# A change to a kernel

A Trainium2 kernel in Tile. Each change is traced through the code before it is run; then its result is given, and at the end why.

## The inputs

From the reference program:

~~~python
D_MODEL = 1024
BATCH = 1
SEQ = 1024
DEPTH = 2
DEC_BATCH = 8
DEC_SEQ = 4
PAST_LEN = 2048
PAGE_SIZE = 128
N_EVEN = (DEPTH + 1) // 2
N_ODD = DEPTH // 2
A_HEADS = 4
A_QK_DIM = 64
A_V_DIM = 2 * A_QK_DIM
A_Q_W = A_HEADS * 2 * A_QK_DIM
A_V_W = A_HEADS * A_V_DIM
B_CH = 512
CONV_W = 31
EVEN_IN = 2 * A_Q_W + A_V_W + 2 * B_CH
EVEN_MIX = A_V_W + B_CH
C_WIDTH = D_MODEL
GROUP_CH = 16
N_GROUPS = C_WIDTH // GROUP_CH
STATE_P = 64
D_FF = 4 * D_MODEL
Q_BLOCK = 128
RMS_EPS = 1e-6
SUBLN_EPS = 1e-5
LN_EPS = 1e-5
DT_MIN = 1e-3
DT_MAX = 1e-1
kernel_name = "hybrid_diffattn_conformer_s5_step"
_first_inputs = setup_inputs
_narrow_inputs = setup_inputs
~~~

The reference program's inputs, by name, type and shape:

~~~text
x_prompt: float32 [1, 1024, 1024]
x_sample: float32 [8, 4, 1024]
cache_k: float32 [1, 160, 128, 4, 2, 64]
cache_v: float32 [1, 160, 128, 4, 128]
page_table: int32 [8, 16]
state_conv: float32 [1, 8, 30, 512]
state_ssm_re: float32 [1, 8, 64, 64]
state_ssm_im: float32 [1, 8, 64, 64]
g_mix_pre: float32 [2, 1024]
g_mix_post: float32 [2, 1024]
g_ffn_pre: float32 [2, 1024]
g_ffn_post: float32 [2, 1024]
w_in_even: float32 [1, 1024, 2560]
lambda_qk: float32 [1, 4, 64]
subln_g: float32 [1, 128]
conv_w: float32 [1, 31, 512]
conv_b: float32 [1, 512]
conv_ln_g: float32 [1, 512]
conv_ln_b: float32 [1, 512]
w_out_even: float32 [1, 1024, 1024]
w_in_odd: float32 [1, 1024, 1024]
ssm_a_re: float32 [1, 64, 64]
ssm_a_im: float32 [1, 64, 64]
ssm_b_re: float32 [1, 64, 64, 16]
ssm_b_im: float32 [1, 64, 64, 16]
ssm_c_re: float32 [1, 64, 16, 64]
ssm_c_im: float32 [1, 64, 16, 64]
ssm_d: float32 [1, 1024]
ssm_log_dt: float32 [1, 64]
w_gate_odd: float32 [1, 1024, 1024]
w_out_odd: float32 [1, 1024, 1024]
w_ffn_up: float32 [2, 1024, 4096]
w_ffn_down: float32 [2, 4096, 1024]
~~~

## The kernel

This version passes the check below. Parts that the changes do not touch are left out, as marked.

~~~python
import math
from contextlib import ExitStack
import concourse.bass as bass
import concourse.tile as tile
from concourse import mybir
from concourse._compat import with_exitstack
F32 = mybir.dt.float32
F32R = mybir.dt.float32r
BF16 = mybir.dt.bfloat16
I32 = mybir.dt.int32
AF = mybir.ActivationFunctionType
ALU = mybir.AluOpType
AX = mybir.AxisListType
P = 128
D = 1024
KT = D // P
NP = 1024
NS = 32
T = NP + NS
CH = 352
NCH = T // CH
T2 = T // 2
DFF = 4096
NSLAB = 48
NH = 5
NB = 4
PW, RT = 7.0, 0.9
XA = ()
TR = 1.0
HP, YV, PE, EP = (0, 2), (7,), 14.0, ((1, 1), (2, 1))
def chunk(c):
    return slice(c * CH, (c + 1) * CH)
def blocks(c):
    out = []
    t = c * CH
    while t < (c + 1) * CH:
        lim = min((c + 1) * CH, NP if t < NP else T)
        n = min(P, lim - t)
        out.append((t, n))
        t += n
    return out
class Step:
    def __init__(self, ctx, tc, a, o):
        self.tc, self.nc, self.a, self.o = tc, tc.nc, a, o
        self.slabs = ctx.enter_context(tc.tile_pool(name="slabs", bufs=NSLAB))
        self.cst = ctx.enter_context(tc.tile_pool(name="cst", bufs=1))
        self.half = ctx.enter_context(tc.tile_pool(name="half", bufs=2))
        self.dram = ctx.enter_context(tc.tile_pool(name="dram", bufs=1, space=bass.MemoryType.DRAM))
        self.n = 0
        self.bg = []
        self.pre = {}
        self.vn = T
    def psum(self):
        st = ExitStack()
        self.ps = st.enter_context(self.tc.tile_pool(name=self.nm("ps"), bufs=8,
                                                     space=bass.MemoryType.PSUM))
        return st
    def nm(self, s):
        self.n += 1
        return f"{s}_{self.n}"
    def S(self, name, dt=F32):
        return self.slabs.tile([P, T], dt, tag="slab", name=self.nm(name))
    def H(self, name, dt=F32):
        return self.half.tile([P, CH], dt, tag="h", bufs=NH, name=self.nm(name))
    def PS(self, name, dt=F32):
        return self.ps.tile([P, 512], dt, tag="ps", name=self.nm(name))
    def C(self, shape, name, dt=F32):
        return self.cst.tile(shape, dt, tag=name, name=name)
    def V(self, n):
        if self.vn + n > T:
            self.vs, self.vn = self.S("keep"), 0
        v = self.vs[:, self.vn:self.vn + n]
        self.vn += n
        return v
    def dma(self, out, in_):
        i = self.nc.sync.dma_start(out, in_)
        self.tc.keep_in_program_order(i)
        self.last_dma = i.ins
        return i
    def bg_add(self, gen, rate):
        self.bg.append([gen, rate, 0.0])
    def pump(self, us):
        for e in list(self.bg):
            e[2] += us * e[1]
            while e[2] > 0:
                try:
                    e[2] -= next(e[0])
                except StopIteration:
                    self.bg.remove(e)
                    break
    def drain(self):
        while self.bg:
            self.pump(1.0)
    def consts(self):
        nc, a = self.nc, self.a
        self.ident = self.C([P, P], "ident")
        nc.gpsimd.memset(self.ident, 0.0)
        nc.gpsimd.affine_select(self.ident, self.ident, pattern=[[-1, P]], compare_op=ALU.not_equal,
                                fill=1.0, base=0, channel_multiplier=1)
        onef = self.S("onef")[:, :P]
        nc.gpsimd.memset(onef, 1.0)
        self.ones = self.C([P, P], "ones", F32R)
        nc.vector.tensor_copy(self.ones, onef)
        self.eps = self.C([P, 1], "eps")
        nc.vector.memset(self.eps, 1e-6)
        self.gain = {}
        for _ in self.gains(["g_mix_pre"]):
            pass
# ... lines 109 to 116 left out
        pt = self.PS("gt")
# ... lines 118 to 122 left out
    def g(self, k, l, i):
        j = l * KT + i
        return self.gain[k][:, j:j + 1]
    def newton(self, out, m):
        nc = self.nc
        nc.scalar.activation(out, m, AF.Abs_reciprocal_sqrt)
        nc.vector.tensor_mul(m, m, out)
        nc.vector.scalar_tensor_tensor(m, m, -0.5, out, op0=ALU.mult, op1=ALU.mult)
        nc.vector.scalar_tensor_tensor(out, m, 1.5, out, op0=ALU.add, op1=ALU.mult)
    def factor_of(self, out, ssq):
        nc = self.nc
        t = self.H("rs_t")[:, :CH]
        nc.scalar.activation(out, ssq, AF.Abs_reciprocal_sqrt, scale=1.0 / D, bias=self.eps)
        nc.scalar.activation(t, out, AF.Square, scale=math.sqrt(0.5 / D))
        nc.vector.scalar_tensor_tensor(t, ssq, 1e-6 * D, t, op0=ALU.add, op1=ALU.mult)
        nc.vector.scalar_tensor_tensor(out, t, -1.5, out, op0=ALU.add, op1=ALU.mult)
    def colsum(self, s, n):
        pt = self.PS("cs")
        self.nc.tensor.matmul(pt[:, :n], self.ones.bitcast(F32), s, start=True, stop=True)
        return pt[:, :n]
    def unit_cols(self, src, m):
        return src[:, m * P:(m + 1) * P].rearrange("(k p) m -> p k m", p=P)
    def wprep(self, src, k, m, eng=None):
        nc = self.nc
        n = k * m
        raw, lo = self.S("wraw"), self.S("wlo", F32R)
        self.dma(raw[:, :n].rearrange("p (k m) -> p k m", k=k), src)
        hi = self.S("whi", F32R)
        nc.scalar.copy(hi[:, :n], raw[:, :n])
        (eng or nc.vector).tensor_sub(lo[:, :n], raw[:, :n], hi[:, :n])
        return tuple(z[:, :n].rearrange("p (k m) -> p k m", k=k) for z in (hi, lo))
    def mm3(self, out, w, x, first, last):
        nc = self.nc
        (wh, wl), (xh, xl) = w, x
        nc.tensor.matmul(out, wh, xh, start=first, stop=False)
        nc.tensor.matmul(out, wh, xl, start=False, stop=False)
        nc.tensor.matmul(out, wl, xh, start=False, stop=last)
    def block(self, w, ms, X, c, pt=None, ks=None):
        first = pt is None
        if first:
            pt = self.PS("mm")
        wh, wl = w
        nk = len(X)
        ks = ks or range(nk)
        for k in ks:
            xh, xl = X[k]
            self.mm3(pt[:, :CH], (wh[:, k, ms], wl[:, k, ms]), (xh[:, chunk(c)], xl[:, chunk(c)]),
                     first and k == ks[0], k == nk - 1)
        return pt if ks[-1] < nk - 1 else pt[:, :CH]
    def split(self, hi, lo, x, scale=None):
        nc = self.nc
        if scale is None:
            nc.scalar.copy(hi, x)
            nc.vector.tensor_sub(lo, x, hi)
        else:
            nc.scalar.activation(hi, x, AF.Copy, scale=scale)
            nc.vector.scalar_tensor_tensor(lo, x, scale, hi, op0=ALU.mult, op1=ALU.subtract)
    def x_load(self, c):
        a = self.a
        xs = []
        for t, n in blocks(c):
            xt = self.S("xt")
            self.dma(xt[:n, :D], a["x_prompt"][0, t:t + n, :] if t < NP else
                     a["x_sample"].rearrange("b t d -> (b t) d")[t - NP:t - NP + n, :])
            xs.append((xt, t, n))
        return xs
    def x_factor(self, xs, c, r):
        nc = self.nc
        cc = self.half.tile([P, 12], F32, tag="pst", bufs=3, name=self.nm("rc"))
# ... lines 192 to 199 left out
        pt = self.PS("rb")
# ... lines 201 to 209 left out
        X, res, gk, l = x
# ... lines 211 to 235 left out
    def ysum(self, y, c, k, s):
        nc = self.nc
        if k == 0:
            nc.scalar.activation(s, y[:, chunk(c)], AF.Square)
        else:
            q = self.H("sq")
            nc.scalar.activation(q, y[:, chunk(c)], AF.Square)
            (nc.vector if k in YV else nc.gpsimd).tensor_add(s, s, q)
    def res_load(self, res, c):
        out = []
        for k0 in range(0, KT, 3):
            n = min(3, KT - k0)
            t = self.S("hres")
            self.dma(t[:, :n * CH].rearrange("p (k t) -> p k t", k=n), res[k0:k0 + n, :, chunk(c)].rearrange("k p t -> p k t"))
            out += [t[:, i * CH:(i + 1) * CH] for i in range(n)]
        return out
    def post(self, y, c, s, gk, l, h, nxt):
        nc = self.nc
        yield PW
# ... lines 255 to 282 left out
    def end(self, y, c, s, gk, l, h):
# ... lines 284 to 288 left out
        def turn(src, i, q):
            t, n = rows[i]
            pt = self.PS("oT")
            for j in range(4):
                nc.tensor.transpose(pt[:n, j * P:(j + 1) * P], src[4 * q + j][:, t:t + n], self.ident)
            return pt[:n, :]
# ... lines 295 to 306 left out
        pt = self.PS("cs")
        m = self.half.tile([P, 12], F32, tag="pst", bufs=3, name=self.nm("rc"))
# ... lines 309 to 318 left out
        for i, q in halves:
# ... lines 320 to 327 left out
            for t0, t1, dst in ((0, NP, o["y_prompt"][0]), (NP, T, o["y_sample"].rearrange("b t d -> (b t) d"))):
                a0, a1 = max(c * CH + t, t0), min(c * CH + t + n, t1)
                if a0 < a1:
                    self.dma(dst[a0 - t0:a1 - t0, 512 * q:512 * q + 512], z[a0 - c * CH - t:a1 - c * CH - t])
    def posts(self, y, product, us, gk, l, res, nxt, early=None):
        hs = [self.res_load(res, c) for c in range(NCH if nxt is None else 1)]
        h = hs.pop(0)
        gen, self.fins = iter(()), []
        for c in range(NCH):
            s = self.H("ssq")
            left = 0.0
            end = self.end(y, c, s, gk, l, h) if nxt is None and c == NCH - 1 else iter(())
            for t in product(c, s):
                left += t * (PW + (9.0 if nxt is not None else PE)) / us
                while left > 0:
                    left -= next(gen, 1e9)
                next(end, None)
            for _ in gen:
                pass
            if nxt is None and c == NCH - 1:
                for _ in end:
                    pass
                return
            if c == NCH - 1:
                self.factor(1)
            h1 = self.res_load(res, c + 1) if nxt is not None and c < NCH - 1 else None
            gen = self.post(y, c, s, gk, l, h, nxt)
            h = h1 or (hs.pop(0) if hs else None)
            if c == 0 and early is not None:
                early()
        self.tail = gen
        self.bg_add(gen, RT)
    def factor(self, n):
        for _ in range(n):
            if self.fins:
                s2, r = self.fins.pop(0)
                self.factor_of(r, self.colsum(s2, CH))
    def chunk_ready(self, c):
        if c == 1:
            self.factor(1)
        elif c == 2:
            for _ in self.tail:
                pass
            self.bg = [e for e in self.bg if e[0] is not self.tail]
            self.factor(1)
    def new(self, X, g, l, sums=False):
        return X, self.S("r"), self.dram.tile([KT, P, T], F32, name=self.nm("res")), g, l, sums
# ... lines 375 to 402 left out
        def part(x):
            o = self.S("op", F32R)
            v = [o[:, 512 * i:512 * i + 512].rearrange("p (k m) -> p k m", k=4) for i in range(2)]
            self.split(v[0], v[1], x)
            return v
# ... lines 408 to 436 left out
    def ffn_seq(self, G):
        seq, f = [], 0
        groups = [G] * ((32 - 4) // G) + [4]
        for u in range(32):
            seq.append(("u", u))
            while u >= NB and u >= f + groups[0] and len(groups) > 1:
                seq += [("d", f, groups[0], j) for j in range(groups[0])]
                f += groups.pop(0)
        while groups:
            seq += [("d", f, groups[0], j) for j in range(groups[0])]
            f += groups.pop(0)
        return seq
    def ffn_prep(self, l, e):
        a = self.a
        if e[0] == "u":
            return self.wprep(self.unit_cols(a["w_ffn_up"][l], e[1]), KT, P)
        f, g, j = e[1:]
        n = D // g
        return self.wprep(a["w_ffn_down"][l][f * P:(f + g) * P, j * n:(j + 1) * n].rearrange(
            "(k p) m -> p k m", p=P), g, n)
    def ffn_early(self, l, G):
        self.pre = {i: self.ffn_prep(l, e) for i, e in enumerate(self.ffn_seq(G)[:NB])}
    def ffn(self, l, X, r, res, nxt, G, early=None):
        nc = self.nc
        seq = self.ffn_seq(G)
        w, self.pre = self.pre, {}
        def prep(i):
            if i < len(seq) and i not in w:
                w[i] = self.ffn_prep(l, seq[i])
        hid = {}
        y = [None] * KT
        last = len(seq) - 4
        def up(i, c):
            u = seq[i][1]
            if c == 0:
                hid[u] = self.S("hh", F32R), self.S("hl", F32R)
            hh, hl = hid[u]
            pt = self.block(w[i], slice(0, P), X, c)
            t1 = self.H("t")
            nc.vector.scalar_tensor_tensor(t1, pt, 0.0, r[:, chunk(c)], op0=ALU.max, op1=ALU.mult)
            nc.scalar.activation(t1, t1, AF.Square)
            self.split(hh[:, chunk(c)], hl[:, chunk(c)], t1)
            self.pump(3.7)
# ... lines 480 to 519 left out
        def product(c, s):
            for k in range(KT):
                pt = self.block(w[last + k // 2], slice((k % 2) * P, (k % 2 + 1) * P), hs, c)
                yc = y[k][:, chunk(c)]
                nc.vector.tensor_add(yc, yc, pt)
                self.ysum(y[k], c, k, s)
                yield 1.85
        self.posts(y, product, 14.8, "g_ffn_post", l, res, nxt, early)
    def ffn_q(self, l, X, r, res, nxt, early=None, beside=None):
        nc = self.nc
        w, self.pre = self.pre, {}
        hd = self.dram.tile([32, P, T], F32, name=self.nm("hid"))
        up_w = self.a["w_ffn_up"][l]
        raws = {}
        slot = [None, 3]
        def raw(u):
            if u < 32:
                raws[u] = [self.S("wq") for _ in range(2)]
                for i in range(2):
                    self.dma(raws[u][i][:, :1024].rearrange("p (k m) -> p k m", k=4),
                             up_w[512 * i:512 * i + 512, u * P:(u + 2) * P].rearrange("(k p) m -> p k m", p=P))
        def up(u, c):
            pt = self.block(w[u], slice(0, P), X, c)
            t1 = self.H("t")
            nc.vector.scalar_tensor_tensor(t1, pt, 0.0, r[:, chunk(c)], op0=ALU.max, op1=ALU.mult)
            if slot[1] == 3:
                slot[:] = self.S("hp"), 0
            h = slot[0][:, chunk(slot[1])]
            slot[1] += 1
            nc.scalar.activation(h, t1, AF.Square)
            self.dma(hd[u][:, chunk(c)], h)
            self.pump(3.7)
        for u in range(NB):
            if u not in w:
                w[u] = self.ffn_prep(l, ("u", u))
        ops = []
        for c in range(NCH):
            self.chunk_ready(c)
            if c == NCH - 1:
                raw(NB)
                steps = self.quads(raws[NB])
            for u in range(NB):
                up(u, c)
                if c == NCH - 1:
                    del w[u]
                    if u:
                        ops.append(next(steps))
        slot[0] = None
        self.drain()
        B = T2
        for k in range(4):
            z = self.T[2][k][:, B:]
            self.split(X[k][0][:, B:], X[k][1][:, B:], z)
            self.T[2][k] = z = None
        both = lambda t: [(z[:, :B], z[:, B:]) for z in t]
        lo, hi = slice(0, B), slice(B, T)
        rhs = [[(h[:, lo], l_[:, lo]) for h, l_ in X[:4]], both(self.T[1]), [(h[:, lo], l_[:, lo]) for h, l_ in X[4:]],
# ... lines 577 to 581 left out
        def prep(i):
            if i < len(seq) and i not in wd:
                wd[i] = self.ffn_prep(l, seq[i])
        def hload(u):
            if u < 32 and u not in hid:
                z = self.S("hr")
                self.dma(z, hd[u])
                hid[u] = self.S("hh", F32R), self.S("hl", F32R)
                self.split(*hid[u], z)
        def ahead():
            prep(0)
            yield
            for u in range(4):
                if u == 2:
                    prep(1)
                hload(u)
                yield
        first, more = True, None
        for u in range(NB, 32, 2):
            hu, hv = self.S("hu"), self.S("hv")
            nxt_ops = []
            if u == 30:
                more = ahead()
            else:
                raw(u + 2)
            nsteps = None
            for p in range(7):
                while len(ops) <= p:
                    ops.append(next(steps))
                wh, wl = ops[p]
                for x in range(2):
                    xs = slice(264 * x, 264 * x + 264)
                    pt = self.PS("mq")[:, :264]
                    for k in range(4):
                        xh, xl = rhs[p][k]
                        self.mm3(pt, (wh[:, k], wl[:, k]), (xh[:, xs], xl[:, xs]), k == 0, k == 3)
                    c0, c1 = slice(264 * x, 264 * x + 264), slice(B + 264 * x, B + 264 * x + 264)
                    if p == 0:
                        nc.scalar.copy(hu[:, c0], pt)
                    elif p == 1:
                        nc.vector.tensor_add(hu[:, c1], hu[:, c0], pt)
                    elif p == 2:
                        nc.vector.tensor_add(hu[:, c0], hu[:, c0], pt)
                    elif p == 3:
                        nc.vector.tensor_add(hv[:, c0], hu[:, c1], pt)
                    elif p == 4:
                        nc.vector.tensor_add(hu[:, c1], hu[:, c1], pt)
                        nc.vector.tensor_add(hv[:, c1], hv[:, c0], pt)
                    elif p == 5:
                        nc.vector.tensor_add(hu[:, c1], hu[:, c1], pt)
                    else:
                        nc.vector.tensor_add(hv[:, c0], hv[:, c0], pt)
                wh = wl = None
                ops[p] = None
                if p == 5:
                    nc.vector.scalar_tensor_tensor(hu, hu, 0.0, r, op0=ALU.max, op1=ALU.mult)
                    nc.scalar.activation(hu, hu, AF.Square)
                    self.dma(hd[u], hu)
                if more is not None:
                    next(more, None)
                elif p >= 0:
                    if nsteps is None:
                        nsteps = self.quads(raws[u + 2])
                        raws.pop(u, None)
                    nxt_ops.append(next(nsteps))
            nc.vector.scalar_tensor_tensor(hv, hv, 0.0, r, op0=ALU.max, op1=ALU.mult)
            nc.scalar.activation(hv, hv, AF.Square)
            self.dma(hd[u + 1], hv)
            ops, steps = nxt_ops, nsteps
        X = rhs = None
        for u in range(4):
            hload(u)
        if beside is not None:
            beside()
        y = [None] * KT
        last = len(seq) - 4
        for i, (_, f, g, j) in enumerate(seq[:last]):
            prep(i + 2)
            hload(f + 4 + j)
            hs = [hid[f + i_] for i_ in range(4)]
            for m in range(2):
                k = 2 * j + m
                if f == 0:
                    y[k] = self.S("y")
                for c in range(NCH):
                    pt = self.block(wd[i], slice(m * P, (m + 1) * P), hs, c)
                    yc = y[k][:, chunk(c)]
                    if f == 0:
                        nc.scalar.copy(yc, pt)
                    else:
                        nc.vector.tensor_add(yc, yc, pt)
                    self.pump(1.84)
            del wd[i]
            if j == 3:
                for i_ in range(4):
                    del hid[f + i_]
        for j in range(4):
            prep(last + j)
        self.drain()
        hs = [hid[28 + i_] for i_ in range(4)]
        def product(c, s):
            for k in range(KT):
                pt = self.block(wd[last + k // 2], slice((k % 2) * P, (k % 2 + 1) * P), hs, c)
                yc = y[k][:, chunk(c)]
                nc.vector.tensor_add(yc, yc, pt)
                self.ysum(y[k], c, k, s)
                yield 1.85
        self.posts(y, product, 14.8, "g_ffn_post", l, res, nxt, early)
    def gemm_prep(self, w):
        wt = {}
        def prep(m):
            if m < 8:
                wt[m] = self.wprep(self.unit_cols(w, m), KT, P)
        prep(0)
        prep(1)
        return wt, prep
    def gemm_post(self, w, Z, gk, l, res, nxt, early=None):
        nc = self.nc
        y = []
        wt, prep = w
        for m in range(4):
            prep(m + 2)
            y.append(self.S("y"))
            for c in range(NCH):
                pt = self.block(wt[m], slice(0, P), Z, c)
                nc.scalar.copy(y[m][:, chunk(c)], pt)
            del wt[m]
        prep(6)
        prep(7)
        for m in range(4, 8):
            y.append(self.S("y"))
        def product(c, s):
            for m in range(4):
                self.ysum(y[m], c, m, s)
            for m in range(4, 8):
                pt = self.block(wt[m], slice(0, P), Z, c)
                nc.scalar.copy(y[m][:, chunk(c)], pt)
                self.ysum(y[m], c, m, s)
                yield 3.7
        self.posts(y, product, 14.8, gk, l, res, nxt, early)
LEADK, LEADV, RKI, RK, RV, SMW = 3, 6, 0.45, 1.4, 1.1, 6.0
NX, FX, LF = 4, (2, 2, 4), 2
K1 = 2
FS, FF = ((0, 1), (0, 2)), (2, 1)
LAM = 0.8 - 0.6 * math.exp(-0.3 * 0)
TH, RC, RE = 24, 1.0, 1.0
KA, SL = 1, 1.0
CV, CN, DL = 0.7, 1.0, 5.0
class Step0(Step):
# ... lines 731 to 782 left out
        pt = self.PS("cp")
# ... lines 784 to 797 left out
    def lam(self):
        nc, lp = self.nc, self.lp
        nc.scalar.activation(lp[:, 2:4], lp[:, 0:2], AF.Exp)
        nc.vector.tensor_sub(lp[:, 4:5], lp[:, 3:4], lp[:, 2:3])
        self.co = self.C([P, 1], "co")
        nc.vector.tensor_scalar(self.co, lp[:, 4:5], -LAM, None, op0=ALU.add)
        self.rowco = self.C([P, 1], "rowco")
        nc.vector.tensor_scalar(lp[:, 5:6], self.co, -1.0, None, op0=ALU.add)
        nc.vector.tensor_scalar(self.rowco, lp[:, 5:6], self.pf[:, 1:2], 1.0, op0=ALU.mult, op1=ALU.add)
# ... lines 807 to 841 left out
    def convs(self, tiles, cd):
        nc = self.nc
        s = None
        for k in range(4):
# ... lines 846 to 857 left out
            a = None
        while not self.projected:
            yield 1.0
        self.bg_add(self.conv_norm(s, cd), CN)
    def conv_out(self, u):
        nc, o = self.nc, self.o
        yield 12.0
        pt = self.PS("cvo")
# ... lines 866 to 871 left out
        pt = self.PS("cvo")
# ... lines 873 to 878 left out
    def rows_rsqrt(self, sq, n, m, r):
        nc = self.nc
        w = CH if n == T else min(n, 512)
        for n0 in range(0, n, w):
            c = slice(n0, n0 + w)
            pt = self.PS("cs")[:, :w]
            nc.tensor.matmul(pt, self.ones.bitcast(F32), sq[:, c], start=True, stop=True)
            nc.scalar.activation(r[:, c], pt, AF.Abs_reciprocal_sqrt, scale=1.0 / m, bias=self.eps5)
            nc.scalar.activation(sq[:, c], r[:, c], AF.Square, scale=math.sqrt(0.5 / m))
# ... lines 888 to 891 left out
    def conv_norm(self, s, cd):
# ... lines 893 to 898 left out
        for c in range(NCH):
            pt = self.PS("cs")
            nc.tensor.matmul(pt[:, :CH], self.ones.bitcast(F32), s[:, chunk(c)], start=True, stop=True)
            nc.scalar.activation(r[:, chunk(c)], pt[:, :CH], AF.Copy, scale=1.0 / 512)
            yield 0.6
# ... lines 904 to 916 left out
        for k in range(4):
            self.dma(cd[k], acc[k])
        self.normed = True
    def out_units(self, half):
        wt = {}
        w = self.a["w_out_even"][0][512 * half:512 * half + 512]
        def prep(p):
            if p < 4 and p not in wt:
                wt[p] = self.wprep(w[:, 256 * p:256 * p + 256].rearrange("(k p) m -> p k m", p=P), 4, 256)
        return wt, prep
    def conv_half(self, cd, y):
        nc = self.nc
        while not self.normed:
            yield 1.0
        wt, prep = self.out_units(1)
        Z = []
        for k in range(4):
            cz = self.S("cz")
            self.dma(cz, cd[k])
            Z.append((self.S("zh", F32R), self.S("zl", F32R)))
            yield 1.0
            self.split(*Z[k], cz)
# ... lines 939 to 948 left out
    def page_numbers(self, i, n):
        with ExitStack() as st:
            st.enter_context(self.tc.issue_after(self.last_dma))
            return self.nc.values_load_multi_w_load_instructions(
                self.pt_sb[0:1, i:i + n], engines=[mybir.EngineType.SP], min_val=0,
                max_val=self.a["cache_k"].shape[1] - 1,
                skip_runtime_bounds_check_because="an entry of the page table is the number of a page")[1]
    def pages(self, x):
        src = self.a["cache_" + x][0].rearrange("n p h c d -> n p (h c d)" if x == "k" else "n p h d -> n p (h d)")
        raw = {}
        def load(i):
            if i < 64:
                g, pr, s = i // 32, i % 32 // 4, i % 4
                raw[i] = self.S("pg")
                for j, v in enumerate(self.page_numbers(16 * (4 * g + s) + 2 * pr, 2)):
                    self.dma(raw[i][:, 512 * j:512 * j + 512], src[bass.ds(v, 1)].rearrange("o p d -> p (o d)"))
        return load, raw
    def decode_k(self, qs, ks):
# ... lines 967 to 969 left out
        def turn(i, j):
# ... lines 971 to 978 left out
            pv = pt.rearrange("p (h t) -> p h t", h=4)
            if j == 0 or not self.projected:
                nc.scalar.copy(tv[:, :, j, :], pv)
            else:
# ... lines 983 to 985 left out
        def strips(sc, g, cols, rhs):
            for h in range(4):
                for s in range(4):
                    nc.tensor.matmul(sc[32 * s:32 * s + 32, cols], qs[:, h, 4 * g + s, :], rhs(s, h), start=h == 0, stop=h == 3)
# ... lines 990 to 995 left out
        for i in range(64):
# ... lines 997 to 1001 left out
            if pr == 0 and s == 0:
                SA, SB = self.S("SA"), self.S("SB")
# ... lines 1004 to 1023 left out
    def decode_v(self, vs, aS):
# ... lines 1025 to 1031 left out
        for i in range(64):
            g, pr, s = i // 32, i % 32 // 4, i % 4
            load(i + LEADV)
            if pr == 0 and s == 0:
# ... lines 1036 to 1038 left out
                O = self.PS("O")
# ... lines 1040 to 1061 left out
    def heads_of(self, ob, g, aS):
        nc = self.nc
        pt = self.PS("oh")
        for h in range(4):
            nc.tensor.transpose(pt[:, h * P:(h + 1) * P], ob[:, h * P:(h + 1) * P], self.ident)
        tm = self.half.tile([P, 4, 4, 4], F32, tag="otm", bufs=1, name=self.nm("otm"))
        for h in range(4):
            q = pt[:, h * P:(h + 1) * P].rearrange("p (s r) -> p s r", s=4)
            nc.scalar.copy(tm[:, h], q[:, :, 8 * h + 4:8 * h + 8])
            nc.vector.tensor_add(aS[:, h, 4 * g:4 * g + 4, :], q[:, :, 8 * h:8 * h + 4], tm[:, h])
    def dec_softmax(self, g, SA, SB):
# ... lines 1073 to 1087 left out
        PT = []
        for q in range(4):
            pt = self.PS("pT")
            for j in range(4):
                kt = 4 * q + j
                S_ = SA if kt < 8 else SB
# ... lines 1094 to 1099 left out
        pt = self.PS("pT")
# ... lines 1101 to 1105 left out
    def head_load(self, h, qd, kd, vd):
        q, v = self.S("q"), self.S("v")
        k = [self.S("k") for _ in range(2)]
        self.dma(q[:, :NP], qd[h, :, :NP])
        for c in range(2):
            for e in range(2):
                self.dma(k[c][64 * e:64 * e + 64, :NP], kd[h, 64 * c:64 * c + 64, :NP])
        vv = v[:, :1024].rearrange("p (i d) -> p i d", i=8)
        self.dma(vv, vd[:NP, h * P:(h + 1) * P].rearrange("(i p) d -> p i d", p=P))
        return q, k, v
    def head_split(self, q, k, v):
        nc = self.nc
        Q, K = [], []
# ... lines 1119 to 1128 left out
    def scores(self, i, qk, st, hs, pc):
        nc = self.nc
        Q, K = qk
# ... lines 1132 to 1135 left out
        def product(c):
            kh, kl = K[c]
            for n0 in range(0, nk, 512):
                w = min(nk - n0, 512)
                wm = max(w, 256)
                sp = self.PS("sp")
                diag = n0 + w == nk
                nc.tensor.matmul(sp[:, :wm], Q[c][:, lq], kh[:, n0:n0 + wm], start=True, stop=False)
                nc.tensor.matmul(sp[:, :wm], Q[c][:, lq], kl[:, n0:n0 + wm], start=False, stop=not diag)
                if diag:
                    nc.tensor.matmul(sp[:, w - P:w], self.identb, self.cmask, start=False, stop=True)
                parts[c].append((sp, n0, w))
        def most(c):
            for x, (sp, n0, w) in enumerate(parts[c]):
                nc.vector.reduce_max(st[:, 2 * c + x:2 * c + x + 1], sp[:, :w], axis=AX.X)
            mx = st[:, 4 + c:5 + c]
            if len(parts[c]) == 2:
                nc.vector.tensor_scalar(mx, st[:, 2 * c:2 * c + 1], st[:, 2 * c + 1:2 * c + 2], -0.125, op0=ALU.max,
                                        op1=ALU.mult)
            else:
                nc.vector.tensor_scalar(mx, st[:, 2 * c:2 * c + 1], -0.125, None, op0=ALU.mult)
        def expo(c):
            if i < 4:
                if c == 0:
                    both[0] = self.S("p")
                p = both[0][:, 512 * c:512 * c + 512]
            else:
                p = self.S("p")
            for x, (sp, n0, w) in enumerate(parts[c]):
                nc.scalar.activation(p[:, n0:n0 + w], sp[:, :w], AF.Exp, bias=st[:, 4 + c:5 + c], scale=0.125,
                                     accum_out=st[:, 6 + 2 * c + x:7 + 2 * c + x])
            pc.append(p)
# ... lines 1168 to 1205 left out
    def values(self, i, W, V, at, hs):
        nc = self.nc
        pt = self.PS("av")
        for e in range(2):
            n = i + e
            for kt in range(n):
                nc.tensor.matmul(pt[:, e * P:(e + 1) * P], W[kt // 4][:, kt % 4, e], V[:, kt], start=kt == 0, stop=kt == n - 1)
        nc.scalar.copy(at[:, (i - 1) * P:(i + 1) * P], pt[:, :256])
        for e in range(2):
            b = i - 1 + e
            nc.scalar.activation(self.H("t")[:, :P], pt[:, e * P:(e + 1) * P], AF.Square, scale=hs[:, b:b + 1],
                                 accum_out=hs[:, 8 + b:9 + b])
# ... lines 1218 to 1226 left out
        for _ in range(3):
# ... lines 1228 to 1237 left out
    def prompt(self, first, qd, kd, vd, at, when, then):
# ... lines 1239 to 1241 left out
        for t in range(len(blk) + 2):
            if t == when:
                then()
            if t < len(blk):
# ... lines 1246 to 1251 left out
                st = self.half.tile([P, 12], F32, tag="pst", bufs=3, name=self.nm("pst"))
# ... lines 1253 to 1261 left out
            if t >= 2:
# ... lines 1263 to 1266 left out
                if i == 7:
                    del hd[h]
                    self.bg_add(self.head_norm(at[h], hs[h]), SL)
    def subln(self, at, n):
        nc = self.nc
        sq, r = self.S("sq"), self.S("sr")
        nc.scalar.activation(sq[:, :n], at[:, :n], AF.Square)
        yield 2.0
        yield from self.rows_rsqrt(sq, n, P, r)
        nc.vector.scalar_tensor_tensor(at[:, :n], at[:, :n], self.subg, r[:, :n], op0=ALU.mult, op1=ALU.mult)
        yield 1.0
    def tokens(self, src, n_tok, put):
        nc = self.nc
        for i in range(9):
            n = P if i < 8 else NS
            pt = self.PS("tok")
            for h in range(4):
                nc.tensor.transpose(pt[:n, h * P:(h + 1) * P], src[h][:, i * P:i * P + n], self.ident)
            st = self.S("tok")
            nc.scalar.copy(st[:n, :512], pt[:n, :])
            put(i, n, st)
            yield 0.5
    def mixer0(self):
# ... lines 1290 to 1293 left out
        def prep(i):
            if i < len(seq) and i not in wt:
                wt[i] = self.wprep(self.unit_cols(win, seq[i]), KT, P)
        xs = {0: self.x_load(0)}
        X = [tuple(self.S(n, F32R) for n in ("xh", "xl")) for _ in range(KT)]
        res = self.dram.tile([KT, P, T], F32, name="res")
        x = X, res, "g_mix_pre", 0
        self.late = []
        r0 = self.V(CH)
# ... lines 1303 to 1306 left out
        for k, _ in enumerate(self.x_rows(xs[0], 0, x, None)):
            if k == K1:
                prep(1)
        qd = self.dram.tile([4, P, T], F32, name="qd")
        kd = self.dram.tile([4, P, T], F32, name="kd")
        vd = self.dram.tile([NP, 512], F32, name="vd")
        cd = self.dram.tile([4, P, T], F32, name="cd")
        aS = self.V(P).rearrange("p (h b t) -> p h b t", h=4, b=8)
        tiles, kv, u = [], [], []
        self.normed = self.projected = self.kready = False
        def part(i, c, pt=None):
# ... lines 1318 to 1322 left out
            d = out[i]
            if pt is None:
                pt = self.block(wt[i], slice(0, P), X, c)
            o = 30 if 12 <= m < 16 else 0
# ... lines 1327 to 1355 left out
        def whole(i):
# ... lines 1357 to 1361 left out
            if m >= 12:
                u.append(d)
                tiles.append(d)
                if m == 15:
                    self.bg_add(self.conv_out(list(u)), 1.0)
            elif m < 4:
                h = m
# ... lines 1369 to 1373 left out
            else:
# ... lines 1375 to 1384 left out
                if m == 7:
                    self.bg_add(self.tokens(list(kv), T, put_k), 1.0)
                    kv.clear()
                elif m == 11:
                    self.bg_add(self.tokens(list(kv), T, put_v), 0.2)
                    kv.clear()
        def put_k(i_, n, st):
            dst = o["new_k_prompt"][0, 0, i_ * P:(i_ + 1) * P].rearrange("t h c d -> t (h c d)") if i_ < 8 \
                else o["new_k_sample"][0].rearrange("b t h c d -> (b t) (h c d)")
            self.dma(dst, st[:n, :512])
        def put_v(i_, n, st):
            if i_ < 8:
                self.dma(o["new_v_prompt"][0, 0, i_ * P:(i_ + 1) * P].rearrange("t h d -> t (h d)"), st[:, :512])
                self.dma(vd[i_ * P:(i_ + 1) * P], st[:, :512])
            else:
                self.dma(o["new_v_sample"][0].rearrange("b t h d -> (b t) (h d)"), st[:n, :512])
                nc.scalar.copy(vS[:NS, :], st[:NS, :512])
        first = []
        ahead = [self.gains(["g_mix_post", "g_ffn_pre", "g_ffn_post"]), self.consts0(), self.conv_state()]
        factors, rs = [], []
        for c in range(NCH):
            rows, pts = iter(()), []
            for i in range(NX):
# ... lines 1408 to 1438 left out
                if (c, i) == (1, 1):
                    for e in ahead:
                        for _ in e:
                            pass
                    self.bg_add(self.convs(tiles, cd), CV)
                if i == LF:
                    for e in self.late:
# ... lines 1446 to 1451 left out
        QB = self.S("QB")[:, :1024]
        nc.gpsimd.memset(QB, 0.0)
        QB = QB.rearrange("p (h b r) -> p h b r", h=4, b=8)
# ... lines 1455 to 1458 left out
        for i in range(NX, 20):
            prep(i + 2)
            if i == NX + 4:
                self.bg_add(self.decode_k(QB, kS), RKI)
            for c in range(NCH):
                part(i, c)
            whole(i)
        first = first[0]
        at = []
        self.lam()
        self.weights, self.ready = [], False
        self.projected = True
        for e in self.bg:
            if e[0].__name__ == "decode_k":
                e[1] = RK
        self.bg_add(self.decode_v(vS, aS), RV)
        u = None
        y = []
        for us_ in self.prompt(first, qd, kd, vd, at, TH, lambda: self.bg_add(self.conv_half(cd, y), RC)):
            self.pump(us_)
        for e in self.bg:
            if e[0].__name__ == "conv_half":
                e[1] = RE
        wt, prep = self.out_units(0)
        prep(0)
        prep(1)
        Z = [None] * 4
        for us_ in self.finish(at, Z):
            self.pump(us_)
        prep(2)
        prep(3)
        self.ffn_early(0, 2)
        self.drain()
        av = aS.rearrange("p h b t -> p (h b t)")
        for _ in self.subln(av, P):
            pass
        for k in range(4):
            self.split(Z[k][0][:, NP:T], Z[k][1][:, NP:T], av[:, NS * k:NS * k + NS])
        X = Z + [(self.S("zh", F32R), self.S("zl", F32R)) for _ in range(4)]
        nxt = self.new(X, "g_ffn_pre", 0)
        def product(c, s):
            for m in range(8):
                pt = self.block(wt[m // 2], slice(m % 2 * P, m % 2 * P + P), Z, c)
                yc = y[m][:, chunk(c)]
                nc.vector.tensor_add(yc, yc, pt)
                self.ysum(y[m], c, m, s)
                yield 1.85
        self.posts(y, product, 14.8, "g_mix_post", 0, res, nxt)
        return nxt
    def finish(self, at, Z):
        nc = self.nc
        for k in range(4):
            while any(e[0].__name__ == "head_norm" for e in self.bg):
                yield 1.0
            Z[k] = (self.S("zh", F32R), self.S("zl", F32R))
            for q in range(2):
                pt = self.PS("aT")
                for j in range(4):
                    c = slice((4 * q + j) * P, (4 * q + j + 1) * P)
                    nc.tensor.transpose(pt[:, j * P:(j + 1) * P], at[k][:, c], self.ident)
                zh, zl = (z[:, 512 * q:512 * q + 512] for z in Z[k])
                nc.scalar.activation(zh, pt, AF.Copy, scale=self.gain_h)
                nc.vector.scalar_tensor_tensor(zl, pt, self.gain_h, zh, op0=ALU.mult, op1=ALU.subtract)
            yield 1.0
LOG2E = 1.4426950408889634
LN2 = math.log(2.0)
MAGIC = 12582912.0
NC5 = 264
NS5 = 8
def head_bits(x, bits):
    if x == 0.0:
        return 0.0
    m, e = math.frexp(x)
    return math.ldexp(math.trunc(m * (1 << bits)) / (1 << bits), e)
class Step5(Step0):
    def q5(self):
        return self.V(32)
    def ts(self, out, x, s1, op0, s2=None, op1=None):
        if op1 is None:
            self.nc.vector.tensor_scalar(out, x, s1, None, op0=op0)
        else:
            self.nc.vector.tensor_scalar(out, x, s1, s2, op0=op0, op1=op1)
    def stt(self, out, x, s, y, op0, op1):
        self.nc.vector.scalar_tensor_tensor(out, x, s, y, op0=op0, op1=op1)
    def round_(self, out, x, scale):
        self.ts(out, x, scale, ALU.mult, MAGIC, ALU.add)
        self.ts(out, out, -MAGIC, ALU.add)
    def horner(self, out, r, cs):
        self.ts(out, r, cs[-1], ALU.mult)
        for c in reversed(cs[:-1]):
            self.stt(out, out, c, r, ALU.add, ALU.mult)
# ... lines 1550 to 1597 left out
    def cmul(self, o, x, y, t, eng=None):
        v = eng or self.nc.vector
        v.tensor_mul(o[0], x[0], y[0])
        v.tensor_mul(t, x[1], y[1])
        v.tensor_sub(o[0], o[0], t)
        v.tensor_mul(o[1], x[0], y[1])
        v.tensor_mul(t, x[1], y[0])
        v.tensor_add(o[1], o[1], t)
    def params5(self):
        nc, a, dr = self.nc, self.a, self.dram
        V = self.V
        self.vn = T
        self.mats = dr.tile([16, P, 1024], F32, name="mats")
        self.tabs = dr.tile([16, P, 1024], F32, name="tabs")
        self.tmat = dr.tile([4, P, 1024], F32, name="tmat")
# ... lines 1613 to 1648 left out
        pt = self.PS("pq")
# ... lines 1650 to 1674 left out
        nc.vector.tensor_mul(pw[1][:, :, 1], mag, sn)
        p_ = lambda j: (pw[0][:, :, j], pw[1][:, :, j])
        self.cmul(p_(2), p_(1), p_(1), t)
        self.cmul(p_(3), p_(2), p_(1), t)
# ... lines 1679 to 1844 left out
    def core(self, uts, z):
# ... lines 1846 to 1852 left out
        def load(u):
            if u >= 16:
                return
            mt, tb = self.S("mt"), self.S("tb")
            self.dma(mt[:, :1024], self.mats[u])
            self.dma(tb[:, :1024], self.tabs[u])
            st[u] = mt, tb
            if u % 4 == 0:
                tmt[u // 4] = self.S("tm")
                self.dma(tmt[u // 4][:, :1024], self.tmat[u // 4])
        def pack(m):
            pk = self.S("pk")
            ut = uts.pop(m)
            for x in range(4):
                for s in range(4):
                    move(x, s, pk[32 * s:32 * s + 32, NC5 * x:NC5 * x + NC5], ut[32 * x:32 * x + 32, NC5 * s:NC5 * s + NC5])
            pks[m] = pk
        def move(x, s, dst, src):
            if (x + s) % 4 in MV:
                nc.scalar.copy(dst, src)
            else:
                self.dma(dst, src)
        def tables(g):
            tb = st[g // 2][1]
            j = 256 * (g % 2)
            return tb[:, j:j + 256], tb[:, 512 + j:768 + j]
        load(0)
        load(1)
        for t in range(35):
            if t < 32:
                m, x = t // 4, t % 4
                if t % 2 == 0 and t:
                    load(t // 2 + 1)
                while m not in pks:
                    if m in uts:
                        pack(m)
# ... lines 1889 to 1895 left out
                C, S_ = tables(t)
                xi = []
                for i in range(2):
                    pt = self.PS("x5")
                    nc.tensor.matmul(pt[:, :NC5], mt[:, 256 * j + P * i:256 * j + P * i + P], pks[m][:, cols],
                                     start=True, stop=True)
                    xi.append(pt)
                yield 0.9
                w1 = self.S("w1")
                W1[t] = w1
                XR, XI = (w[:, NS5:NC5] for w in xi)
# ... lines 1907 to 1912 left out
            if 2 <= t <= 33:
                g = t - 2
                w1, w2 = W1.pop(g), W2[g % 4]
                hv = w2[:, 526:1056].rearrange("p (i c) -> p i c", i=2)
                nc.gpsimd.tensor_add(hv[:, :, 9:265], w1[:, 0:512].rearrange("p (i c) -> p i c", i=2),
                                     w2[:, 0:512].rearrange("p (i c) -> p i c", i=2))
                nc.gpsimd.tensor_copy(self.fp[:, :, g], hv[:, :, 264])
            if t < 32:
                w1 = W1[t]
                nc.gpsimd.tensor_add(w1[:, 0:512], w1[:, 0:512], w1[:, 512:1024])
                yield 0.4
            if 1 <= t <= 32:
                g = t - 1
                w1, w2 = W1[g], W2[g % 4]
                C, S_ = tables(g)
# ... lines 1928 to 1935 left out
                (nc.vector if g % 4 in D2V else nc.gpsimd).tensor_mul(w1[:, 256:512], gi, C)
                hv = w2[:, 526:1056].rearrange("p (i c) -> p i c", i=2)
                nc.scalar.copy(hv[:, :, 0:NS5], self.h0[:, :, g, :])
                yield 0.2
            if t >= 3:
# ... lines 1941 to 1947 left out
                Y = self.PS("y5")
                o = P * (g % 8)
                nc.tensor.matmul(Y[:, :NC5], tmt[g // 8][:, o:o + P], pks[m][:, cols], start=True, stop=False)
                for i in range(2):
                    b = 512 + 256 * j + P * i
# ... lines 1953 to 1962 left out
    def z_split(self, z, Z, gone):
        for m in range(8):
            while len(z) <= m or not gone:
                yield 1.0
            per = z[m].rearrange("p (s c) -> p c s", s=4)
            zh, zl = self.S("zh", F32R), self.S("zl", F32R)
            for t0, t1, c0, c1 in ((0, NP, NS5, NC5), (NP, T, 0, NS5)):
                nat = [w[:, t0:t1].rearrange("p (c s) -> p c s", s=4) for w in (zh, zl)]
                self.split(nat[0], nat[1], per[:, c0:c1])
            Z.append((zh, zl))
            yield 1.0
    def states_out(self):
# ... lines 1975 to 1977 left out
        tv = t1[:, :256].rearrange("p (x b) -> p x b", b=8)
        kb = lambda i: self.k5[:, i, :].unsqueeze(2).broadcast_to([P, 32, 8])
        for i, (a0, a1) in enumerate(((0, 2), (1, 0))):
            nc.gpsimd.tensor_mul(tv, self.h0[:, 0], kb(a0))
# ... lines 1982 to 1996 left out
    def in_prep(self, i):
        w = self.a["w_in_odd" if i < 8 else "w_gate_odd"][0]
        return self.wprep(self.unit_cols(w, i % 8), KT, P)
    def mixer1_early(self):
        self.pre = {i: self.in_prep(i) for i in range(NB)}
    def mixer1(self, X, r, res):
        nc, a = self.nc, self.a
        wt, self.pre = self.pre, {}
        def prep(i):
            if i < 16 and i not in wt:
                wt[i] = self.in_prep(i)
        uts, open_, z, Z, gone = {}, {}, [], [], []
        self.bg_add(self.core(uts, z), R5)
        self.bg_add(self.z_split(z, Z, gone), 0.3)
        def product(m, c):
            if c == 0:
                open_[m] = self.S("u5")
            uv = open_[m].rearrange("p (s c) -> p c s", s=4)
            pt = self.block(wt[m], slice(0, P), X, c)
            for t0, t1, c0 in ((c * CH, min((c + 1) * CH, NP), NS5 + 88 * c), (NP, T, 0)):
                if t0 == NP and c < NCH - 1:
                    continue
                n = (t1 - t0) // 4
                self.stt(uv[:, c0:c0 + n, :], pt[:, t0 - c * CH:t1 - c * CH].rearrange("p (c s) -> p c s", s=4), -1.0,
                         r[:, t0:t1].rearrange("p (c s) -> p c s", s=4), ALU.mult, ALU.mult)
            if c == NCH - 1:
                uts[m] = open_.pop(m)
                del wt[m]
            self.pump(3.7)
# ... lines 2026 to 2036 left out
                product(m, c)
        X = None
        gone.append(1)
        self.drain()
        part = {(m, c): self.block(wt[8 + m], slice(0, P), Z, c, None, range(7)) for m in range(2) for c in range(NCH)}
        G = []
        for m in range(8):
            if 1 < m + 2 < 8:
                prep(m + 10)
            elif m == 6:
                wo = self.gemm_prep(a["w_out_odd"][0])
            gh, gl = self.S("gh", F32R), self.S("gl", F32R)
            for c in range(NCH):
                if m < 2:
                    pt = self.block(wt[8 + m], slice(0, P), Z, c, part.pop((m, c)), [7])
                else:
                    pt = self.block(wt[8 + m], slice(0, P), Z, c)
                sg = self.H("t")
                nc.scalar.activation(sg, pt, AF.Sigmoid)
                for t0, t1, c0 in ((c * CH, min((c + 1) * CH, NP), NS5 + 88 * c), (NP, T, 0)):
                    if t0 == NP and c < NCH - 1:
                        continue
                    n = (t1 - t0) // 4
                    sv = sg[:, t0 - c * CH:t1 - c * CH].rearrange("p (c s) -> p c s", s=4)
                    nc.vector.tensor_mul(sv, z[m].rearrange("p (s c) -> p c s", s=4)[:, c0:c0 + n, :], sv)
                self.split(gh[:, chunk(c)], gl[:, chunk(c)], sg)
            del wt[8 + m]
            G.append((gh, gl))
        self.states_out()
        nxt = self.new(G, "g_ffn_pre", 1, True)
        self.gemm_post(wo, G, "g_mix_post", 1, res, nxt, lambda: self.ffn_early(1, 4))
        return nxt
R5, MV, D2V = 1.4, (0, 1, 2, 3), ()
@with_exitstack
def tile_step(ctx, tc, a, o):
    s = Step5(ctx, tc, a, o)
    with s.psum():
        s.consts()
        X, r, res = s.mixer0()[:3]
        s.bg_add(s.params5(), RP)
        nxt = s.new(X, "g_mix_pre", 1)
        s.ffn(0, X, r, res, nxt, 2, s.mixer1_early)
        X, r, res = s.mixer1(*nxt[:3])[:3]
        s.ffn_q(1, X, r, res, None)
RP = 0.7
_INS = ["x_prompt", "x_sample", "cache_k", "cache_v", "page_table", "state_conv", "state_ssm_re", "state_ssm_im",
        "g_mix_pre", "g_mix_post", "g_ffn_pre", "g_ffn_post", "w_in_even", "lambda_qk", "subln_g", "conv_w", "conv_b",
        "conv_ln_g", "conv_ln_b", "w_out_even", "w_in_odd", "ssm_a_re", "ssm_a_im", "ssm_b_re", "ssm_b_im", "ssm_c_re",
        "ssm_c_im", "ssm_d", "ssm_log_dt", "w_gate_odd", "w_out_odd", "w_ffn_up", "w_ffn_down"]
_OUTS = [("y_prompt", (1, 1024, 1024)), ("y_sample", (8, 4, 1024)),
         ("new_k_prompt", (1, 1, 1024, 4, 2, 64)), ("new_v_prompt", (1, 1, 1024, 4, 128)),
         ("new_k_sample", (1, 8, 4, 4, 2, 64)), ("new_v_sample", (1, 8, 4, 4, 128)),
         ("new_conv_prompt", (1, 1, 30, 512)), ("new_conv_sample", (1, 8, 30, 512)),
         ("new_ssm_re_prompt", (1, 1, 64, 64)), ("new_ssm_im_prompt", (1, 1, 64, 64)),
         ("new_ssm_re_sample", (1, 8, 64, 64)), ("new_ssm_im_sample", (1, 8, 64, 64))]
def kernel(**inputs):
    import numpy as np
    import concourse.bacc as bacc
    from concourse.bass_utils import run_bass_kernel_spmd
    nc = bacc.Bacc("TRN2", target_bir_lowering=False, num_devices=1)
    arrays, a, o = {}, {}, {}
    for name in _INS:
        x = np.ascontiguousarray(inputs[name])
        arrays["in_" + name] = x
        a[name] = nc.dram_tensor("in_" + name, x.shape, mybir.dt.from_np(x.dtype), kind="ExternalInput").ap()
    for name, shape in _OUTS:
        o[name] = nc.dram_tensor("out_" + name, shape, F32, kind="ExternalOutput").ap()
    with tile.TileContext(nc, schedule_with_timeline_sim=True) as tc:
        tile_step(tc, a, o)
    r = run_bass_kernel_spmd(nc, [arrays], core_ids=[0])
    return tuple(r.results[0]["out_" + name] for name, _ in _OUTS)
~~~

## The check

Each version is built for the chip and then run in the instruction-level simulator with its race detector on. The run must end, and the outputs must be finite and agree with the reference within bounds. A version can fail by a data race, a semaphore race, a deadlock, NaN or inf, wrong values, a read of memory that it has not written, or a refusal by the build. The simulator fills memory that was never written with NaN and refuses most reads of bytes that still belong to an earlier tile. Tile gives a tile its slot at its first write; tiles of one tag take their slots in the order in which the code first writes them, while other ready work may be reordered; a deadlock over slots is found when the kernel is built.

## Change 1, to the kernel above

~~~diff
--- before.py
+++ after.py
@@ -1495,7 +1495,7 @@
         for k in range(4):
             self.split(Z[k][0][:, NP:T], Z[k][1][:, NP:T], av[:, NS * k:NS * k + NS])
         X = Z + [(self.S("zh", F32R), self.S("zl", F32R)) for _ in range(4)]
-        nxt = self.new(X, "g_ffn_pre", 0)
+        nxt = self.new(X, "g_ffn_pre", 0, True)
         def product(c, s):
             for m in range(8):
                 pt = self.block(wt[m // 2], slice(m % 2 * P, m % 2 * P + P), Z, c)
@@ -2073,12 +2073,11 @@
     with s.psum():
         s.consts()
         X, r, res = s.mixer0()[:3]
-        s.bg_add(s.params5(), RP)
         nxt = s.new(X, "g_mix_pre", 1)
-        s.ffn(0, X, r, res, nxt, 2, s.mixer1_early)
+        s.ffn_q(0, X, r, res, nxt, s.mixer1_early, lambda: s.bg_add(s.params5(), RP))
         X, r, res = s.mixer1(*nxt[:3])[:3]
         s.ffn_q(1, X, r, res, None)
-RP = 0.7
+RP = 1.4
 _INS = ["x_prompt", "x_sample", "cache_k", "cache_v", "page_table", "state_conv", "state_ssm_re", "state_ssm_im",
         "g_mix_pre", "g_mix_post", "g_ffn_pre", "g_ffn_post", "w_in_even", "lambda_qk", "subln_g", "conv_w", "conv_b",
         "conv_ln_g", "conv_ln_b", "w_out_even", "w_in_odd", "ssm_a_re", "ssm_a_im", "ssm_b_re", "ssm_b_im", "ssm_c_re",
~~~

### Trace

1. Hunks in order.
 - mixer0: `self.new(X, "g_ffn_pre", 0, True)` sets the `sums` flag, so layer 0's mixer `posts` also fills `self.T` (tag "slab", 48 slots).
 - tile_step: `ffn` with G=2 becomes `ffn_q(0, ..., s.mixer1_early, lambda: ...)`. This adds DRAM `hd`, the quadrant products (PSUM tag "ps") and slabs hu, hv, hp, hr and wq.
 - tile_step: `params5` moves from before the FFN to `beside`.
 - `RP` goes from 0.7 to 1.4.

2. Do the prepared weights fit? `ffn_early(0, 2)` prepares `ffn_seq(2)[:NB]`. The sequence adds down items only when `u >= NB`, so entries 0..3 are ("u",0)..("u",3). ffn_q takes `w, self.pre = self.pre, {}` and reads `w[u]` for u in 0..3. Same keys, same shapes: closed.

3. Is `self.T` defined before `self.T[2][k]` is read? The writer, `sums`, is left out. The flag is the one mixer1 passes, and the tail that would fill T is exhausted by `chunk_ready(2)`, then `self.drain()`, before `z = self.T[2][k][:, B:]`. In code order the read follows the tail; Tile orders the accesses.

4. Does overwriting X matter? `self.split(X[k][0][:, B:], X[k][1][:, B:], z)` destroys the second token half of X[0..3]. Chunk products 0..2 of u=0..3 come earlier in code, and Tile keeps write-after-read order. The next layer's X is written by the final `posts`, after all quadrant products. No value is lost.

5. `hd`: `self.dma(hd[u], hu)` and `self.dma(hd[u + 1], hv)`, together for u=4..31, and per-chunk stores for u=0..3 come before `self.dma(z, hd[u])`. In the u=30 pair, `ahead` loads only u=0..3. hd[31] is stored before the second phase. Tracked DRAM tiles; ordered.

6. Does r survive? r is used until `scalar_tensor_tensor(hv, hv, 0.0, r...)` at u=30. The new r from `s.new(X, "g_mix_pre", 1)` is another tile, first written by the final post. Closed.

7. Is params5 complete before mixer1? `beside()` adds it before the down loop, and `self.drain()` ahead of the final product exhausts `self.bg`. Its tables are written before `core` loads them. Closed.

8. Slots in the second phase: in layer 1 the call has `nxt` None, so X has no later access and its 16 slabs return. In layer 0, `nxt = s.new(X, "g_mix_pre", 1)` holds the same tiles, which the final post writes and mixer1 reads. `X = rhs = None` in ffn_q drops only local names, so 16 slabs stay held throughout the phase.

9. By hand for f=0. Before the loop, hload(0..3) gives 8 slabs.
 - j=0: prep(2), hload(4), y0, y1.
 - j=1: prep(3), hload(5), y2, y3.
 - j=2: prep(4), hload(6), y4, y5.
 - j=3: prep(5), hload(7), then y6, y7.
 When y7 is first written the held slabs are X 16, hid 0..3 8, hid 4..7 8, y 8 and wd[3], wd[4], wd[5] 6. That is 46, with raw and hr already returned. Two of 48 remain.

10. Can anything among the 46 return first? hid[0..3] are read by the j=3 matmuls, whose results go to y6 and y7. hid[4..7], wd[4] and wd[5] serve group f=4, whose adds read y already formed and which comes later. wd[3] is in use. X waits for the final post. So nothing returns before y7 has a slot.

11. What else holds slabs there? By k=7, at least 18 calls `self.pump(1.84)` have run at rate 1.4, about 46 units of params5. params5 begins with `self.vn = T`, so its first `V` opens a new "keep" slab, and `self.h0`, `self.k5`, `self.fp` must last until mixer1. Its printed steps use mag, sn, pw and t, and it builds [P, 1024] table rows; `matmul` work and trigonometry need slab temporaries. Any three live slabs make 49. Much of its body is left out, so the exact number at this point cannot be formed.

12. Could params5 return its own temporaries? Its later allocations stand behind y6 and y7 in code order under the one tag, so a temporary whose last reader needs a new slab waits for y7, while y7 waits for a slot. The cycle closes: D. The old `ffn` with G=2 retired hidden blocks in twos, so this pile-up did not meet params5.

13. Final `posts`: X 16, y 8, hs 8 and wd 8 are as in the old ffn's last group; early's weights wait there for wd to return. No new fault. Winograd-type rounding in layer 0 adds some error; the bounds are not shown.

14. Forecast: the tightest place is f=0, j=3, with 46 slabs fixed and params5 beside them. A slot deadlock at build is the likeliest failure. A pass remains possible if params5 holds at most two slabs then.

Verdict before the run: it deadlocks (chance of passing: 39 in 100).

### Result

The version deadlocked.

~~~text
DeadlockException: Deadlock detected!
Tile hh_1924_14192 (needed by I-14194, InstTensorCopy from kernel.py::175) is waiting for a slot of tag 'slab' of pool 'slabs' (bufs=48); all of that tag's slots are held by bbar_1863_13759, bd_1895_13972, cq_1876_13853, hh_1827_13379, hh_1841_13519, hh_1854_13655, hh_1870_13787, hh_1887_13906, hh_1906_14042, hl_1828_13380, hl_1842_13520, hl_1855_13656, hl_1871_13788, hl_1888_13907, hl_1907_14043, hr_1923_14190, hs_1654_11612, keep5_1675_11782, nq_1877_13854, tmat_1897_13990, whi_1904_14037, whi_1922_14187, wlo_1903_14035, wlo_1921_14185, y_1652_11594, y_1657_11641, y_1667_11696, y_1671_11739, [cut]
If the tiles on a line above must be live at the same time, raise bufs= for their tag or give some of them another tag.
  line 2103, in kernel: with tile.TileContext(nc, schedule_with_timeline_sim=True) as tc:
~~~

## Trying a fix

Steps 8, 11 and 12 found it, though at f=0: `hh_1924_14192` waits while six `hh`/`hl` pairs and `keep5_1675_11782` sit in 48 slots; the list is cut. X's 16 slabs, dead until the last `posts`, must return; fresh tiles for the next layer, claimed before `posts`, supply that.

~~~diff
--- before.py
+++ after.py
@@ -679,4 +679,8 @@
             prep(last + j)
         self.drain()
+        if nxt is not None:
+            for pair in nxt[0]:
+                for z in pair:
+                    nc.scalar.copy(z[:, :P], self.ident)
         hs = [hid[28 + i_] for i_ in range(4)]
         def product(c, s):
@@ -2074,5 +2078,5 @@
         s.consts()
         X, r, res = s.mixer0()[:3]
-        nxt = s.new(X, "g_mix_pre", 1)
+        nxt = s.new([(s.S("xh", F32R), s.S("xl", F32R)) for _ in range(KT)], "g_mix_pre", 1)
         s.ffn_q(0, X, r, res, nxt, s.mixer1_early, lambda: s.bg_add(s.params5(), RP))
         X, r, res = s.mixer1(*nxt[:3])[:3]
~~~

The old X has no access after the quadrant products, so `params5` gains 16 slabs through the down loop and the drain. The copies claim 16 fresh slabs before `early` asks for weights, so the final `posts` meets X 16, y 8, hs 8 and wd 8, as before, and overwrites the copied columns. Risks are left-out parts of `params5` and `post`, a later slot cycle in `posts`, and the rounding of layer 0's quadrant products. Chance of passing: 77 in 100.

The patched version passed the check.

The run confirms that fresh tiles for the next layer clear the slot deadlock within the check's bounds; the patched version was not run on a chip. It cures the fault and keeps every part of the change. It costs 16 added copies of `ident`, whose values are overwritten. The need for them is not proven. That `params5` and `post` fit rested on left-out lines.

## Why change 1 failed

The rule comes from the check and its message: a tile keeps its slot until its last access, and a new tile of the same tag waits for one. `X = rhs = None` removes no access. The message prints 28 of the 48 holders and none of X's (`zh`, `zl`); the 20 cut from its sorted list are as many as X's 16 and the other four `y` tiles. Before the change, `ffn` with G=2 retired hidden blocks in twos beside `params5`, and `ffn_q` ran only with `nxt` None, where no later post writes X. Which instruction of `params5` closes the cycle is not printed.

On a chip. The build stops while the instructions are being ordered, so no program exists and nothing reaches a chip.

The trace in hindsight. Step 8 decided it: X's 16 slabs stay held because `nxt` shares the tiles; step 11 rightly sets `params5` beside them. Step 12 is false at "waits for y7, while y7 waits for a slot": the waiting tile is a hidden block, and its number lies far above those of the y tiles already held, so f=0 was past. Step 14 is false at "f=0, j=3, with 46 slabs fixed": six hidden pairs held and a seventh wanted mean j=2 of a later group. Step 9's 46 recounts correctly for its point. Step 10 is false at "So nothing returns before y7 has a slot": the j=3 matmuls write tiles of tag "ps", of which there are 8, and only the copies after them write y7, so hid[0..3] and wd[3] can return before y7 has one. Step 11 rested on left-out lines of `params5`; seven of the printed holders (bbar, bd, cq, nq, tmat, keep5, hs) are likely its own. The patched version passed once the next layer had tiles of its own, which bears out step 8.

To carry over. When a routine is reused with a following layer, check whether its input tiles are also the tiles that it writes for the next layer: a later access keeps their slots held, whatever local name is set to None. Then add that count to whatever background work now runs in the same tag.
